# A change to a kernel

A Trainium2 kernel in raw Bass. Each change is traced through the code before it is run; then its result is given, and at the end why.

## The inputs

From the reference program:

~~~python
D_MODEL = 2048
BATCH = 1
SEQ = 256
DEPTH = 1
GRID_W = 64
CTX_LEN = 256
MIX_WIDTH = D_MODEL
DA_HEADS = 8
DA_QK_DIM = 64
DA_V_DIM = 2 * DA_QK_DIM
DA_WIDTH = DA_HEADS * DA_V_DIM
NA_HEADS = 8
NA_HEAD_DIM = 128
NA_WIDTH = NA_HEADS * NA_HEAD_DIM
NA_WIN_ROWS = 8
NA_WIN_COLS = 16
Q_BLOCK = 128
ROPE_BASE = 10000.0
NORM_EPS = 1e-6
SUBLN_EPS = 1e-5
IN_COLS = 4 * DA_WIDTH + 4 * NA_WIDTH
NA_OFF = 4 * DA_WIDTH
CHUNK = 64
D_MIX = D_MODEL
D_CONV = D_MIX // 2
D_MLSTM = D_MIX - D_CONV
CONV_K = 3
M_HEADS = 8
M_HEAD_DIM = D_MLSTM // M_HEADS
D_IN = 3 * D_CONV + 4 * D_MLSTM + 2 * M_HEADS
PEER_HEADS = 8
N_KEYS = 128
N_EXPERTS = N_KEYS * N_KEYS
PEER_TOPK = 16
PEER_QDIM = 256
PEER_HALF = PEER_QDIM // 2
PEER_BLOCK = 128
ALPHA = (2 * DEPTH) ** 0.25
BETA = (8 * DEPTH) ** -0.25
LN_EPS = 1e-5
_drawn_inputs = setup_inputs
def setup_inputs(seed=0):
    out = dict(first_inputs(seed))
    for name, value in second_inputs(seed + 1).items():
        if name != "x":
            out[name + "_2"] = value
    return out
def setup_inputs(seed=0):
    import zlib
    import numpy as np
    out = dict(_drawn_inputs(seed))
    spreads = {}
    factors = {'norm_g': 8.0,
     'b_mod': 3.572,
     'lam_q1': 8.0,
     'lam_k1': 8.0,
     'lam_q2': 3.851,
     'lam_k2': 8.0,
     'subln_g': 8.0,
     'rpb': 8.0,
     'ln_in_b_2': 4.67,
     'conv_b_2': 8.0,
     'mh_norm_g_2': 5.159,
     'ln1_b_2': 5.065,
     'ln2_b_2': 5.616}
    for name, (base, spread) in spreads.items():
        noise = np.random.default_rng([zlib.crc32(name.encode()), seed]).standard_normal(out[name].shape)
        drawn = base * np.exp(spread * noise) if base else spread * noise
        out[name] = __import__('jax').numpy.asarray(drawn.astype(out[name].dtype))
    for name, factor in factors.items():
        out[name] = (out[name] * factor).astype(out[name].dtype)
    return out
~~~

## The kernel

This version passes the check below. Parts that the changes do not touch are left out, as marked.

~~~python
import concourse.bass as bass
from concourse import mybir
from contextlib import ExitStack, contextmanager
T = 256
D = 2048
P = 128
KT = D // P
TT = T // P
WA = 1024
HEADS = 8
SLAB = 1024
LAMBDA_INIT = 0.2
MASKED = -1e30
ALPHA = 2 ** 0.25
N_KEYS = 128
TOPK = 16
N_MOD, N_WIN_A, N_WIN_B, N_OUT, N_WIN2, N_OUT2, N_WQ, N_U, N_V = 96, 64, 64, 32, 112, 32, 32, 256, 256
NRAW = 4
# ... lines 19 to 23 left out
def loop(eng, count, step=1):
    with eng.Fori(0, count // step) as i:
        yield i * step if step > 1 else i
def peer_block_kernel(nc, io):
    F, R = mybir.dt.float32, mybir.dt.float32r
# ... lines 29 to 37 left out
    def sem(name):
        used.append(nc.alloc_semaphore(name=name))
        return used[-1]
# ... lines 41 to 51 left out
    with ctx:
# ... lines 53 to 55 left out
        w_hi = [keep(f"w_hi{i}", [P, SLAB], R) for i in range(2)]
        w_lo = [keep(f"w_lo{i}", [P, SLAB], R) for i in range(2)]
        raw_ready = [lasting_sem(f"raw_ready{i}") for i in range(NRAW)]
        hi_ready = lasting_sem("hi_ready")
        lo_ready = lasting_sem("lo_ready")
        multiplied = lasting_sem("multiplied")
        HALVES = [slice(0, SLAB // 2), slice(SLAB // 2, SLAB)]
        def halves(reg, m):
            return 2 * m if reg is None else reg * 2 + 2 * m
        def past(reg, n, scale=1):
            return n if reg is None else (reg if scale == 1 else reg * scale) + n
        def pairs(eng, before, body, items=2 * HEADS):
# ... lines 68 to 74 left out
        def wait_multiplied(eng, reg, n):
            eng.wait_ge(multiplied, halves(reg, n) + 4)
# ... lines 77 to 97 left out
        def round_slab(act, reg, m):
            raw_wait(act, (reg, m))
            for x, half in enumerate(HALVES):
                act.wait_ge(multiplied, halves(reg, m) + (x + 1))
                act.activation(w_hi[m % 2][:, half], raw[:, m % NRAW, half], ACT.Copy).then_inc(hi_ready, 1)
        def split_slab(dve, reg, m):
            for x, half in enumerate(HALVES):
                dve.wait_ge(hi_ready, halves(reg, m) + (x + 1))
                dve.tensor_tensor(w_lo[m % 2][:, half], raw[:, m % NRAW, half], w_hi[m % 2][:, half].bitcast(F),
                                  ALU.subtract).then_inc(lo_ready, 1)
# ... lines 108 to 113 left out
        def feature_slab(pe, out, reg, m, half, x_hi, x_lo, cols):
            for k in range(8):
# ... lines 116 to 118 left out
                kk = 8 * half + k
                last = mm3(pe, out, (w_hi[m % 2][:, c], w_lo[m % 2][:, c]),
                           (x_hi[:, kk, cols], x_lo[:, kk, cols]), kk == 0, kk == KT - 1)
                if k % 4 == 3:
                    last.then_inc(multiplied, 1)
        def token_slab(pe, outs, reg, m, g, x_hi, x_lo):
            for k in range(2):
                pe.wait_ge(lo_ready, halves(reg, m) + (k + 1))
                c = slice(k * 512, (k + 1) * 512)
                kk = 2 * g + k
# ... lines 129 to 132 left out
                last.then_inc(multiplied, 1)
        PS = ctx.enter_context(nc.psum_tensor("PS", [P, 8, 512], F))
# ... lines 135 to 149 left out
        def chain(eng, name):
            if name not in chains:
                chains[name] = [sem(name), 0]
# ... lines 153 to 184 left out
        def transposed_round(act, done, dst_hi, rounded, banks=(0, 1)):
            for b in range(KT // 2):
                act.wait_ge(done, b + 1)
                act.activation(dst_hi[:, 2 * b:2 * b + 2, :], PS[:, banks[b % 2], :], ACT.Copy).then_inc(rounded, 1)
# ... lines 189 to 196 left out
        def norm_stats(dve, step, y, t, asked):
# ... lines 198 to 201 left out
            dve.tensor_scalar(mv[:, t, 2:3], mv[:, t, 1:2], 1e-5, None, ALU.add).then_inc(asked, 1)
# ... lines 203 to 207 left out
        with ExitStack() as first:
# ... lines 209 to 222 left out
            with ExitStack() as ph:
# ... lines 224 to 238 left out
                x_in = [sem(f"x_in{i}") for i in range(4)]
                c_in = sem("c_in")
                exp_c, silu_c, cc_round, cc_split, sq, rms_asked, rms_given, normed = (
                    sem(n) for n in ("exp_c", "silu_c", "cc_round", "cc_split", "sq", "rms_asked", "rms_given", "normed"))
                tr, tr_out, row_free, row_in, mod_tr, mod_out, lam_asked, lam_given, affine, x_round = (
                    sem(n) for n in ("tr", "tr_out", "row_free", "row_in", "mod_tr", "mod_out", "lam_asked", "lam_given",
                                     "affine", "x_round"))
                tr_outv = sem("tr_outv")
                with stage() as blk:
# ... lines 248 to 264 left out
                    def _(act):
# ... lines 266 to 271 left out
                        act.activation(cc_hi[:, :, :], cc[:, :, :, :].rearrange("p k w c -> p k (w c)"), ACT.Copy).then_inc(cc_round, 1)
                        round_slab(act, None, 0)
                        def copy_row(reg, tile):
                            wait_multiplied(act, None if reg is None else reg * 16, 8 * tile + 8)
                            act.wait_ge(row_free, tile + 1 if reg is None else reg * 2 + (tile + 1))
                            act.activation(mod_row[:, tile % 2, :], PS[:, 6 + tile % 2, :], ACT.Copy).then_inc(row_in, 1)
                        act.sem_inc(row_free, 2)
# ... lines 279 to 291 left out
                        for k in range(0, KT, 2):
                            act.wait_ge(tr, k + 1)
                            act.activation(xT[:, k, :], PS[:, k % 4, :], ACT.Copy).then_inc(tr_out, 1)
# ... lines 295 to 301 left out
                        with loop(act, 2) as q:
                            def upper(k):
                                act.wait_ge(affine, q * 8 + (k + 1))
                                act.activation(x_hi[:, q * 8 + k, :], xT[:, q * 8 + k, :], ACT.Copy).then_inc(x_round, 1)
# ... lines 306 to 313 left out
                    def _(dve):
# ... lines 315 to 350 left out
                        dve.tensor_reduce(lam[:, 0:2], lamp[:, :, :], X, ALU.add).then_inc(lam_asked, 1)
# ... lines 352 to 366 left out
                        with loop(dve, 2) as q:
                            for g in range(16):
                                split_slab(dve, q * 16, 64 + g + 1)
                                if g % 2:
                                    k = g // 2
                                    kk = q * 8 + k
                                    for w in range(2):
                                        part = xT[:, kk, w * T:(w + 1) * T]
# ... lines 375 to 380 left out
                    def _(pe):
                        pe.sem_inc(multiplied, 4)
                        pe.wait_ge(cc_split, 1)
                        def mod_pair(reg, pair):
                            for u in range(2):
# ... lines 386 to 388 left out
                                for g in range(8):
                                    m = 8 * tile + g
                                    for k in range(2):
                                        pe.wait_ge(lo_ready, halves(None if reg is None else reg * 16, m) + (k + 1))
                                        c = slice(k * 512, (k + 1) * 512)
                                        kk = 2 * g + k
                                        mm3(pe, PS[:, 6 + u, :], (cc_hi[:, kk, :], cc_lo[:, kk, :]),
                                            (w_hi[m % 2][:, c], w_lo[m % 2][:, c]), kk == 0, kk == KT - 1).then_inc(multiplied, 1)
                        def mod_transposes(reg, pair):
                            for u in range(2):
# ... lines 399 to 406 left out
                                pe.sem_inc(row_free, 1)
# ... lines 408 to 421 left out
            def project(half_name, q_sb, k_sb, v_sb, g_sb, rope, nxt, ph, more_loads):
                n = half_name
                m0 = base[n]
                src = src_a if n == "a" else src_b
                acc_free, copied, permuted, perm_free = (sem(f"{x}_{n}") for x in ("acc_free", "copied", "permuted", "perm_free"))
                staged = buf(f"staged_{n}", [P, 2, T], F, ph)
                roped = buf(f"roped_{n}", [P, 2, 2, T], F, ph)
                with stage() as blk:
# ... lines 430 to 438 left out
                    def _(act):
                        act.sem_inc(acc_free, 2)
                        for part, dst, width in ((0, q_sb, T), (1, k_sb, 2 * T)):
                            m1 = m0 + 16 * part
                            with loop(act, HEADS, 2) as j:
                                for u in range(2):
# ... lines 445 to 447 left out
                                    if not rope:
                                        act.activation(dst[:, j + u, :], PS[:, u, 0:width], ACT.Copy).then_inc(acc_free, 1)
                                        continue
                                    act.wait_ge(perm_free, j + (8 * part + u + 1))
                                    if part:
                                        act.activation(dst[:, j + u, T:2 * T], PS[:, u, T:2 * T], ACT.Copy)
                                    act.activation(staged[:, u, :], PS[:, u, 0:T], ACT.Copy).then_inc(acc_free, 1)
# ... lines 455 to 465 left out
                    def _(dve):
                        if rope:
                            dve.sem_inc(perm_free, 2)
                        step = chain(dve, f"dve_{n}")
                        rotated = sem(f"rotated_{n}")
                        for part, dst in ((0, q_sb), (1, k_sb)):
                            m1 = m0 + 16 * part
                            with loop(dve, HEADS, 2) as j:
                                for s in range(4):
                                    split_slab(dve, j * 2, m1 + s + 1)
                                for u in range(2 if rope else 0):
                                    dve.wait_ge(permuted, j + (8 * part + u + 1))
                                    dve.tensor_tensor(roped[:, u, 0, :], staged[:, u, :], cos_t, ALU.mult)
                                    dve.tensor_tensor(roped[:, u, 1, :], PS[:, 2 + u, 0:T], sin_t, ALU.mult).then_inc(rotated, 1)
                                    dve.wait_ge(rotated, j + (8 * part + u + 1))
# ... lines 481 to 485 left out
                    def _(pe):
                        for part, cols in ((0, slice(0, T)), (1, slice(0, 2 * T))):
                            m1 = m0 + 16 * part
                            with loop(pe, HEADS, 2) as j:
                                for u in range(2):
                                    pe.wait_ge(acc_free, j + (8 * part + u + 1))
                                    for half in range(2):
                                        feature_slab(pe, PS[:, u, cols], j * 2, m1 + 2 * u + half, half, x_hi, x_lo, cols)
                                for u in range(2 if rope else 0):
                                    pe.wait_ge(acc_free, j + (8 * part + u + 3))
                                    pe.matmul(PS[:, 2 + u, 0:T], perm, staged[:, u, :], start=True, stop=True)\
                                      .then_inc(permuted, 1)
                        for part, nt in ((2, 4), (3, 2)):
                            for c in range(2):
                                m1 = m0 + 16 * part + 8 * c
                                if part == 2 and c == 1:
                                    pe.wait_ge(acc_free, 18)
# ... lines 503 to 509 left out
            def attend_a(q_sb, k_sb, v_sb, g_sb, ph):
# ... lines 511 to 521 left out
                (head_in, scores, mx, nm, exps, recips, recl, p1s, attn, attnT, attnT_sb, pv, o_out, o_squared, sub_g_in,
                 weighted, mean, root, root_r) = (
                    sem("a_" + x) for x in names)
                blank = sem("a_blank")
                with stage() as blk:
# ... lines 527 to 549 left out
                    def _(pe):
# ... lines 551 to 561 left out
                        def start():
                            pe.sem_inc(o_out, 2)
# ... lines 564 to 583 left out
                    def _(dve):
# ... lines 585 to 590 left out
                        def weigh(reg, e):
# ... lines 592 to 599 left out
                            dve.scalar_tensor_tensor(at_[:, t, :], pr[t][:, 0, :], sm[:, t, 6:7], pr[t][:, 1, :],
                                                     ALU.mult, ALU.add).then_inc(attn, 1)
# ... lines 602 to 613 left out
                        part = (1.0 - LAMBDA_INIT) ** 2
# ... lines 615 to 626 left out
                    def _(act):
# ... lines 628 to 634 left out
                        def item(reg, e):
                            t = e % 2
                            act.wait_ge(attnT, past(reg, e + 1, 2))
                            act.activation(atT[:, t, :], PS[:, 4 + t, :], ACT.Copy).then_inc(attnT_sb, 1)
# ... lines 639 to 644 left out
                            act.activation(o_a[:, t, feats], PS[:, 6 + t, 0:P], ACT.Copy).then_inc(o_out, 1)
                            if reg is not None or e + 2 < 2 * HEADS:
                                exponentials(reg, e + 2)
                        def start():
                            exponentials(None, 0)
                            exponentials(None, 1)
                            act.sem_inc(o_squared, 1)
# ... lines 652 to 654 left out
            def attend_b(q_sb, k_sb, v_sb, g_sb, bias, ph):
# ... lines 656 to 661 left out
                head_in, scores, biased, mx, exps, recips, attnT, attnT_sb, pv, o_out = (
                    sem("b_" + x) for x in names)
                scale = float(P) ** -0.5
                with stage() as blk:
# ... lines 666 to 677 left out
                    def _(pe):
# ... lines 679 to 686 left out
                        def start():
                            pe.sem_inc(o_out, 2)
# ... lines 689 to 731 left out
                    def _(act):
# ... lines 733 to 738 left out
                        def item(reg, e):
                            t = e % 2
                            act.wait_ge(attnT, past(reg, e + 1, 2))
                            act.activation(atT[:, t, :], PS[:, 4 + t, :], ACT.Copy).then_inc(attnT_sb, 1)
# ... lines 743 to 754 left out
            for n in ("a", "b"):
                with ExitStack() as ph:
# ... lines 757 to 761 left out
                    if n == "b":
                        bias = buf("bias", [P, TT, HEADS, T], F, ph)
                        bias_in = sem("bias_in")
# ... lines 765 to 787 left out
            with ExitStack() as ph:
# ... lines 789 to 795 left out
                tr, rnd, cp, diag_made, gate_mm, gate_out, xin, gated, resid, squared, asked, given, prod = (
                    sem(x + "_1") for x in ("tr", "rnd", "cp", "diag_made", "gate_mm", "gate_out", "xin", "gated", "resid",
                                            "squared", "asked", "given", "prod"))
                m0 = base["out"]
                with stage() as blk:
# ... lines 801 to 812 left out
                    def _(pe):
                        both = [o_a, o_b]
                        for b in range(KT // 2):
                            if b >= 2:
                                pe.wait_ge(cp, b - 1)
                            for k in range(2):
                                for t in range(TT):
                                    kk = 2 * b + k
# ... lines 821 to 837 left out
                    def _(act):
                        for b in range(KT // 2):
                            act.wait_ge(tr, b + 1)
                            act.activation(oc_hi[:, 2 * b:2 * b + 2, :], PS[:, b % 2, :].rearrange("p (k t) -> p k t", k=2),
                                           ACT.Copy).then_inc(rnd, 1)
                        for q in range(4):
                            act.wait_ge(gate_mm, 4 * q + 4)
                            act.activation(gate_b[:, q * 512:(q + 1) * 512], PS[:, 2 + q % 2, :], ACT.Copy).then_inc(gate_out, 1)
# ... lines 846 to 861 left out
                    def _(dve):
# ... lines 863 to 873 left out
                        dve.sem_inc(gated, 2)
                        dve.wait_ge(gate_out, 4)
                        dve.wait_ge(xin, 64)
                        with loop(dve, 4, 2) as c:
                            for u in range(2):
                                for g in range(8):
                                    split_slab(dve, c * 8, m0 + 8 * u + g + 1)
                                wait_multiplied(dve, c * 8, m0 + 8 * u + 8)
# ... lines 882 to 891 left out
                        def mean_square(t):
                            dve.wait_ge(squared, t + 1)
                            dve.tensor_scalar(mv[:, t, 2:3], mv[:, t, 5:6], 1.0 / D, 1e-6, ALU.mult, ALU.add).then_inc(asked, 1)
# ... lines 895 to 919 left out
        with ExitStack() as ph:
            h_hi = buf2("h_hi", [P, KT, T], R, ph)
            h_lo = buf2("h_lo", [P, KT, T], R, ph)
# ... lines 923 to 930 left out
            tr, rnd, cp, par_in, wg_round, wg_split, gates_done, zeroed, c_copied, conv, conv_free, acc_free, vo_free = (
                sem(x + "_2") for x in ("tr", "rnd", "cp", "par_in", "wg_round", "wg_split", "gates_done", "zeroed", "c_copied",
                                        "conv", "conv_free", "acc_free", "vo_free"))
            m0 = base["in2"]
            with stage() as blk:
# ... lines 936 to 948 left out
                def _(pe):
# ... lines 950 to 958 left out
                    with loop(pe, 2 * HEADS, 2) as j:
                        for u in range(2):
                            pe.wait_ge(acc_free, j + (u + 1))
                            for half in range(2):
                                feature_slab(pe, PS[:, 6 + u, 0:T], j * 2, m0 + 48 + 2 * u + half, half, h_hi, h_lo, slice(0, T))
                    pe.wait_ge(acc_free, 2 * HEADS + 1)
# ... lines 965 to 985 left out
                def _(act):
                    transposed_round(act, tr, h_hi, rnd, banks=(6, 7))
                    act.sem_inc(acc_free, 2)
                    act.wait_ge(par_in, 48)
                    act.activation(wg_hi[:, :, :], wg[:, :, :], ACT.Copy).then_inc(wg_round, 1)
                    with loop(act, HEADS, 2) as j:
                        for u in range(2):
                            for s in range(6):
                                round_slab(act, j * 6, m0 + 6 * u + s + 1)
                            wait_multiplied(act, j * 6, m0 + 6 * u + 4)
                            act.wait_ge(conv_free, j * 3 + (3 * u + 3))
                            act.activation(c_sb[:, u, :], PS[:, 3 * u + 1, 0:T], ACT.Copy).then_inc(c_copied, 1)
                    for part, dst in ((0, q2), (1, k2)):
                        with loop(act, HEADS, 2) as j:
                            for u in range(2):
                                for s in range(2):
                                    round_slab(act, j * 2, m0 + 48 + 16 * part + 2 * u + s + 1)
                                wait_multiplied(act, j * 2, m0 + 48 + 16 * part + 2 * u + 2)
                                act.activation(dst[:, j + u, :], PS[:, 6 + u, 0:T], ACT.Copy).then_inc(acc_free, 1)
# ... lines 1005 to 1019 left out
                def _(dve):
# ... lines 1021 to 1024 left out
                    dve.sem_inc(conv_free, 6)
                    dve.wait_ge(zeroed, 1)
                    split_slab(dve, None, m0 + 1)
                    with loop(dve, HEADS, 2) as j:
                        for u in range(2):
# ... lines 1030 to 1032 left out
                            wait_multiplied(dve, j * 6, m0 + 6 * u + 6)
# ... lines 1034 to 1039 left out
                            dve.tensor_scalar(y, z[:, u, 2:T + 2], tap(2), tap(3), ALU.mult, ALU.add).then_inc(conv, 1)
                            dve.wait_ge(conv, j * 6 + (n + 2))
                            dve.scalar_tensor_tensor(y, z[:, u, 1:T + 1], tap(1), y, ALU.mult, ALU.add).then_inc(conv, 1)
                            dve.wait_ge(conv, j * 6 + (n + 3))
                            dve.scalar_tensor_tensor(y, z[:, u, 0:T], tap(0), y, ALU.mult, ALU.add).then_inc(conv, 1)
# ... lines 1045 to 1065 left out
        with ExitStack() as ph:
# ... lines 1067 to 1080 left out
            (g_abs, g_exp, g_ln, g_dve, g_tr, g_rows, g_b, g_em, g_trb, g_col, par_in, head_in, scores, tri, exps, wts, nums,
             num_sb, dens, hms, o_gate, centred, asked, given, ymr, tr, rnd, cp, neg_made) = (
                sem(x + "_3") for x in ("g_abs", "g_exp", "g_ln", "g_dve", "g_tr", "g_rows", "g_b", "g_em", "g_trb", "g_col",
# ... lines 1084 to 1086 left out
            with stage() as blk:
# ... lines 1088 to 1105 left out
                def _(act):
# ... lines 1107 to 1112 left out
                    act.activation(row[:, 0:2, :], PS[0:HEADS, 7, :].rearrange("p (a t) -> p a t", a=2), ACT.Copy).then_inc(g_rows, 1)
# ... lines 1114 to 1116 left out
                    act.activation(colb[:, :, :, :].rearrange("p t a h -> p (t a h)"), PS[:, 7, 0:32], ACT.Copy).then_inc(g_col, 1)
# ... lines 1118 to 1126 left out
                    def item(reg, e):
                        w = e % 2
                        act.wait_ge(nums, past(reg, e + 1))
                        act.activation(num[:, w, :, :], PS[:, 4 + w, 0:2 * (P + 1)].rearrange("p (t e) -> p t e", t=2),
                                       ACT.Copy).then_inc(num_sb, 1)
# ... lines 1132 to 1139 left out
                    for b in range(4):
                        act.wait_ge(tr, b + 1)
                        act.activation(mix_hi[:, 8 + 2 * b:10 + 2 * b, :], PS[:, b % 2, :].rearrange("p (k t) -> p k t", k=2),
                                       ACT.Copy).then_inc(rnd, 1)
                @blk.tensor
                def _(pe):
# ... lines 1146 to 1177 left out
                    def start():
                        pe.sem_inc(hms, 2)
# ... lines 1180 to 1192 left out
                def _(dve):
# ... lines 1194 to 1208 left out
                    dve.tensor_tensor(row[:, 6, :], row[:, 4, :], row[:, 2, :], ALU.add).then_inc(g_b, 1)
# ... lines 1210 to 1215 left out
                    def mask(reg, e):
# ... lines 1217 to 1219 left out
                        dve.tensor_tensor(ee[:, w, 2, :], PS[:, 2 + w, P:T], tri_m, ALU.add).then_inc(tri, 1)
# ... lines 1221 to 1257 left out
                    dve.tensor_scalar(hv[:, :, 2], hv[:, :, 1], 1e-5, None, ALU.add).then_inc(asked, 1)
# ... lines 1259 to 1275 left out
        with ExitStack() as ph:
            par = [buf2(f"parb{i}", [P, D], F, ph) for i in range(2)]
            par_in, acc_free, resid, asked, given, ready = (
                sem(x + "_4") for x in ("par_in", "acc_free", "resid", "asked", "given", "ready"))
            m0 = base["out2"]
            with stage() as blk:
# ... lines 1282 to 1293 left out
                def _(pe):
                    with loop(pe, 4, 2) as c:
                        for u in range(2):
                            pe.wait_ge(acc_free, c + (u + 1))
# ... lines 1298 to 1308 left out
                def _(dve):
                    step = chain(dve, "dve_out2")
                    dve.sem_inc(acc_free, 2)
                    with loop(dve, 4, 2) as c:
                        for u in range(2):
                            for g in range(8):
                                split_slab(dve, c * 8, m0 + 8 * u + g + 1)
                            wait_multiplied(dve, c * 8, m0 + 8 * u + 8)
                            for t in range(TT):
                                hh = h_buf[:, t, ds(c * 512 + u * 512, 512)]
                                i = dve.scalar_tensor_tensor(hh, hh, ALPHA, PS[:, 2 * u + t, :], ALU.mult, ALU.add)
                            i.then_inc(acc_free, 1)
                    dve.wait_ge(acc_free, 6)
                    dve.wait_ge(par_in, 32)
                    for t in range(TT):
                        norm_stats(dve, step, h_buf, t, asked)
                    for t in range(TT):
                        norm_apply(dve, step, h_buf, t, given, 0, par[0], par[1]).then_inc(ready, 1)
        second.close()
        top = ExitStack()
# ... lines 1329 to 1341 stand in the diff
            dve.wait_ge(tk, count)
            carry(dve)
            for t in range(TT):
                if k == 0:
                    i = dve.max(t8[:, t, 0:8], src[t])
                elif k == 1:
                    dve.max_index(i8[:, t, 0:8], t8[:, t, 0:8], src[t])
                    i = dve.match_replace(rest[:, t, 0:n], t8[:, t, 0:8], src[t], -3.0e38)
                elif k == 2:
                    i = dve.max(t8[:, t, 8:16], rest[:, t, 0:n])
# ... lines 1352 to 1354 left out
        with ExitStack() as ph:
            sv = nc.alloc_sbuf_tensor_at("sv", [P, TT, 2 * HEADS, TOPK], F, offset=pick_at)
            wj_at = nc.sbuf_base
            si = buf3("si", [P, TT, 2 * HEADS, TOPK], F, ph)
            spot = buf3("spot", [P, TT, HEADS, TOPK], U32, ph)
# ... lines 1360 to 1362 left out
            gs = buf3("gs", [P, TT, HEADS, 2], F, ph)
            eid = nc.alloc_sbuf_tensor_at("eid", [P, TT, 2, HEADS, TOPK], F, offset=pick_at + 3 * 2 * T * 4)
            place = buf3("place", [P, TT], F, ph)
            t8 = buf3("t8", [P, TT, TOPK], F, ph)
            i8 = buf3("i8", [P, TT, TOPK], U32, ph)
            eq = nc.alloc_sbuf_tensor_at("eq", [P, TT, 2, 256], F, offset=pick_at + 2 * T * 4)
            rest, cand = eq[:, :, 0, :], eq[:, :, 1, :]
            abu = buf3("abu", [P, TT, 2, TOPK], U32, ph)
            abf = buf3("abf", [P, TT, 2, TOPK], F, ph)
            keys = nc.alloc_sbuf_tensor_at("keys", [P, 2 * HEADS, N_KEYS], F, offset=wt_at)
            qp = nc.alloc_sbuf_tensor_at("qp", [P, 2, T], F, offset=wt_at + 2 * HEADS * N_KEYS * 4)
            tr, rnd, cp, keys_in, q_free, s_done, s_free, tk_q = (
                sem(x + "_5") for x in ("tr", "rnd", "cp", "keys_in", "q_free", "s_done", "s_free", "tk_q"))
            q0 = base["wq"]
            tk, sh, g_exp, g_ready, scattered, acc_free = (
                sem(x + "_u") for x in ("tk", "sh", "g_exp", "g_ready", "scattered", "acc_free"))
            g_in = [sem(f"g_in{i}") for i in range(GB)]
            weighed, wj_round, wj_split, late_in, asked, given, ready, out_done = (
# ... lines 1381 to 1391 stand in the diff
                    sp.dma_start(keys[:, :, :], io["keys"]).then_inc(keys_in, 16)
                    load_slabs(sp, src_wq, base["wq"], NRAW, N_WQ)
                    load_slabs(sp, src_u, base["u"], 0, NRAW)
                    load_slabs(sp, src_u, base["u"], NRAW, N_U)
                    load_slabs(sp, src_v, base["v"], 0, NRAW)
                    load_slabs(sp, src_v, base["v"], NRAW, N_V)
                    for t in range(TT):
                        sp.wait_ge(ready, t + 1)
                        sp.dma_start(io["out"][t * P:(t + 1) * P, :], hb[:, t, :]).then_inc(out_done, 16)
                    sp.wait_ge(out_done, 32)
                @blk.gpsimd
                def _(pool):
                    clear_last_stage(pool)
                    pool.wait_ge(g_blanked, 16)
                    for h in range(HEADS):
                        pool.wait_ge(g_ready, h // GH + 1)
                        for k in range(TOPK):
                            for t in range(TT):
                                pool.indirect_dma_start(g_dram, bass.IndirectOffsetOnAxis(spot[:, t, h, k:k + 1], 0),
                                                        gt[:, t, h, k:k + 1], None, compute_op=ALU.add).then_inc(scattered, 16)
# ... lines 1412 to 1420 stand in the diff
                    def fetch(reg, n):
# ... lines 1422 to 1427 stand in the diff
                        weigh(None, n)
                        pool.wait_ge(weighed, n + 2)
                        fetch(None, n + 2 * GB)
                    wait_multiplied(pool, None, v0)
                    pool.wait_ge(h_stored, 16)
                    pool.dma_start(hb[:, :, :], h_dram).then_inc(late_in, 16)
                    for i, name in enumerate(("ln2_g", "ln2_b")):
                        pool.dma_start(par[i][:, :], bcast(io[name])).then_inc(late_in, 16)
                    with loop(pool, N_KEYS - 4 * GB, 2 * GB) as j:
                        for n in range(2 * GB, 4 * GB, 2):
                            weigh(j, n)
                            pool.wait_ge(weighed, j + (n + 2))
                            fetch(j, n + 2 * GB)
                    for n in range(N_KEYS - 2 * GB, N_KEYS, 2):
                        weigh(None, n)
                @blk.tensor
                def _(pe):
                    transpose_in(pe, h_buf, None, cp, tr, banks=(0, 1))
                    pe.wait_ge(cp, 8)
                    def query(reg, n):
                        r2 = None if reg is None else reg * 2
# ... lines 1449 to 1451 left out
                    def score(reg, n):
                        pe.wait_ge(q_free, n + 3 if reg is None else reg + (n + 3))
                        pe.wait_ge(s_free, n + 1 if reg is None else reg + (n + 1))
                        for t in range(TT):
                            last = pe.matmul(PS[:, 4 + n % 2, t * N_KEYS:(t + 1) * N_KEYS], qp[:, n % 2, t * P:(t + 1) * P],
# ... lines 1457 to 1459 left out
                    query(None, 1)
                    pe.wait_ge(keys_in, 16)
                    score(None, 0)
                    with loop(pe, 2 * HEADS - 2, 2) as j:
                        for u in range(2):
                            query(j, 2 + u)
                            score(j, 1 + u)
                    score(None, 2 * HEADS - 1)
                    def experts(reg, j):
                        pe.wait_ge(acc_free, j + 1 if reg is None else reg + (j + 1))
# ... lines 1470 to 1478 stand in the diff
                        for c in range(2):
                            pe.wait_ge(lo_ready, halves(None if j is None else j * 2, m) + (c + 1))
                            col = slice(c * 512, (c + 1) * 512)
                            for t in range(TT):
                                tok = slice(t * P, (t + 1) * P)
                                last = mm3(pe, PS[:, 4 * t + 2 * a + c, :], (wj_hi[n % 2][:, tok], wj_lo[n % 2][:, tok]),
                                           (w_hi[m % 2][:, col], w_lo[m % 2][:, col]), first, last_one)
                            last.then_inc(multiplied, 1)
                    expert_slab(None, v0, 0, 0, True, False)
                    pe.wait_ge(acc_free, N_KEYS + 2)
# ... lines 1489 to 1491 left out
                    with loop(pe, N_KEYS - 4, 2) as j:
# ... lines 1493 to 1498 left out
                def split_weights(act, dve, j, u):
                    n = u if j is None else j + u
                    if act is not None:
                        act.wait_ge(weighed, n // 2 * 2 + 2 if j is None else j + 2)
                        wait_multiplied(act, None if j is None else j * 2, v0 - 4 + 2 * u + 2)
                        act.activation(wj_hi[u % 2][:, :], wt[:, n, :], ACT.Copy).then_inc(wj_round, 1)
# ... lines 1505 to 1509 left out
                def _(act):
                    transposed_round(act, tr, h_hi, rnd, banks=(0, 1))
                    act.sem_inc(q_free, 2)
                    with loop(act, 2 * HEADS, 2) as j:
                        for u in range(2):
# ... lines 1515 to 1517 left out
                            act.activation(qp[:, u, :], PS[:, 2 + u, 0:T], ACT.Copy).then_inc(q_free, 1)
                    def experts(reg, j):
                        r2 = None if reg is None else reg * 2
                        for s in range(2):
                            round_slab(act, r2, m0 + 2 * j + s + 1)
                        wait_multiplied(act, r2, m0 + 2 * j + 2)
                        act.activation(wt[:, j if reg is None else reg + j, :], PS[:, 6 + j % 2, 0:T], ACT.Gelu).then_inc(acc_free, 1)
                    def gate_exp(b):
                        act.wait_ge(sh, GH * (b + 1))
                        heads = slice(GH * b, GH * (b + 1))
                        act.activation(gt[:, :, heads, :], gt[:, :, heads, :], ACT.Exp).then_inc(g_exp, 1)
                        act.preload_act_table(ACT.Gelu)
                    def walk(first, last):
                        with loop(act, last - first, 2) as j:
                            for u in range(2):
                                experts(j, first + u)
                    act.preload_act_table(ACT.Gelu)
                    act.sem_inc(acc_free, 2)
                    walk(0, J1 // 2 + 2)
# ... lines 1537 to 1543 stand in the diff
                            for s in range(2):
                                if not (last and u == 1 and s == 1):
                                    round_slab(act, None if j is None else j * 2, v0 + 2 * u + s + 1)
                    with loop(act, N_KEYS - 2, 2) as j:
                        pair(j, False)
                    for u in range(2):
                        split_weights(act, None, None, N_KEYS - 2 + u)
                        for s in range(2 - u):
                            round_slab(act, None, v0 + 2 * (N_KEYS - 2 + u) + s + 1)
                    for t in range(TT):
# ... lines 1554 to 1556 left out
                def _(dve):
                    transposed_split(dve, h_hi, h_lo, rnd, cp, banks=(0, 1))
                    dve.sem_inc(s_free, 2)
                    dve.sem_inc(tk_q, 1)
# ... lines 1561 to 1563 left out
                    def rank(reg, n):
                        r2 = None if reg is None else reg * 2
# ... lines 1566 to 1573 left out
                        dve.sem_inc(s_free, 1)
# ... lines 1575 to 1641 left out
                    def finish(b):
# ... lines 1643 to 1649 left out
                        for t in range(TT):
                            dve.tensor_scalar(row(spot, t), row(eid[:, :, 0], t), float(T), place[:, t:t + 1], ALU.mult, ALU.add)
                        dve.wait_ge(g_exp, b + 1)
                        step(dve.tensor_reduce(gs[:, :, heads, 0], gt[:, :, heads, :], X, ALU.add))
# ... lines 1654 to 1656 left out
                                                  gs[:, t, heads, 1:2].broadcast_to([P, GH, TOPK]), ALU.mult)
                        i.then_inc(g_ready, 1)
                    step(dve.tensor_tensor(eq[:, 0, 0, 0:P], ident, cst[:, C_IOTA:C_IOTA + P], ALU.mult))
                    step(dve.tensor_reduce(place[:, 0:1], eq[:, 0, 0, 0:P], X, ALU.add))
                    step(dve.tensor_scalar(place[:, 1:2], place[:, 0:1], float(P), None, ALU.add))
                    dve.sem_inc(tk, 1)
                    with loop(dve, GH + 1) as h:
                        picks(h, 0)
                    finish(0)
                    with loop(dve, GH - 1) as h:
# ... lines 1667 to 1675 stand in the diff
                            for s in range(2):
                                split_slab(dve, j * 2, v0 + 2 * u + s + 1)
                    for u in range(2):
                        split_weights(None, dve, None, N_KEYS - 2 + u)
                        for s in range(2 - u):
                            split_slab(dve, None, v0 + 2 * (N_KEYS - 2 + u) + s + 1)
                    dve.wait_ge(late_in, 48)
                    wait_multiplied(dve, None, v0 + N_V)
                    for t in range(TT):
                        for c in range(4):
                            hh = hb[:, t, c * 512:(c + 1) * 512]
                            i = dve.scalar_tensor_tensor(hh, hh, ALPHA, PS[:, 4 * t + c, :], ALU.mult, ALU.add)
# ... lines 1688 to 1727 left out
def lay_out(i):
# ... lines 1729 to 1732 left out
    half = lambda o: np.concatenate([feature_slabs(w_in[:, o:o + 2 * WA]), token_slabs(w_in[:, o + 2 * WA:o + 4 * WA])])
# ... lines 1734 to 1770 left out
~~~

## The check

Each version is built for the chip and then run in the instruction-level simulator with its race detector on. The run must end, and the outputs must be finite and agree with the reference within bounds. A version can fail by a data race, a semaphore race, a deadlock, NaN or inf, wrong values, a read of memory that it has not written, or a refusal by the build. The simulator fills memory that was never written with NaN and refuses most reads of bytes that still belong to an earlier tile.

## Change 1, to the kernel above

~~~diff
--- before.py
+++ after.py
@@ -1329,13 +1329,13 @@
         ctx.enter_context(top)
         def buf3(name, shape, dt=F, where=top):
             return where.enter_context(nc.sbuf_tensor(name, shape, dt))
-        GB = 4
+        GB = 2
         pick_at = nc.sbuf_base
-        pick = buf3("pick", [P, GB, 2 * T])
+        pick = buf3("pick", [P, 4, 2 * T])
         hT = top.enter_context(ExitStack())
         h_hi_at = nc.sbuf_base
-        h_hi = buf3("h2_hi", [P, KT, T], R, hT)
-        h_lo = buf3("h2_lo", [P, KT, T], R, hT)
+        h_both = buf3("h2", [P, KT, 2, T], R, hT)
+        h_hi, h_lo = h_both[:, :, 0, :], h_both[:, :, 1, :]
         wt_at = nc.sbuf_base
         wt = buf3("wt", [P, N_KEYS, T])
         def top_step(dve, k, src, n, tk, count):
@@ -1381,11 +1381,14 @@
                 sem(x + "_6") for x in ("weighed", "wj_round", "wj_split", "late_in", "asked", "given", "ready", "out_done"))
             hb = nc.alloc_sbuf_tensor_at("hb", [P, TT, D], F, offset=h_hi_at)
             par = [nc.alloc_sbuf_tensor_at(f"parc{i}", [P, D], F, offset=h_hi_at + (TT + i) * D * 4) for i in range(2)]
+            low_out, gelued = (sem(x + "_u") for x in ("low_out", "gelued"))
+            part = pick[:, GB:2 * GB, :].rearrange("p a (b t) -> p (a b) t", b=2)
             m0 = base["u"]
             v0 = base["v"]
             HEAD_SLABS = 8
             GH = HEADS // 2
             J1 = HEADS * HEAD_SLABS // 2
+            JW = J1 + 2
             with stage() as blk:
                 @blk.sync
                 def _(sp):
@@ -1412,9 +1415,9 @@
                         pool.wait_ge(scattered, 16 * TT * TOPK * (h + 1))
                     def weigh(reg, n):
                         b = n // 2 % GB
-                        pool.wait_ge(acc_free, past(reg, n + 4))
+                        pool.wait_ge(gelued, max(JW, n + 2) if reg is None else reg + (n + 2))
                         wait_multiplied(pool, None if reg is None else reg * 2, v0 + 2 * n - 16)
-                        pool.wait_ge(g_in[b], past(reg, 16 * (n // (2 * GB) + 1), 2))
+                        pool.wait_ge(g_in[b], past(reg, 16 * (n // (2 * GB) + 1), 8 // GB))
                         two = wt[:, n:n + 2, :] if reg is None else wt[:, ds(reg + n, 2), :]
                         pool.tensor_tensor(two, two, pick[:, b, :].rearrange("p (j t) -> p j t", j=2), ALU.mult)\
                             .then_inc(weighed, 2)
@@ -1422,6 +1425,7 @@
                         two = g_by_row[:, n:n + 2, :] if reg is None else g_by_row[:, ds(reg + n, 2), :]
                         pool.dma_start(pick[:, n // 2 % GB, :].rearrange("p (j t) -> p j t", j=2), two)\
                             .then_inc(g_in[n // 2 % GB], 16)
+                    pool.wait_ge(acc_free, JW + 2)
                     for n in range(0, 2 * GB, 2):
                         fetch(None, n)
                     for n in range(0, 2 * GB, 2):
@@ -1470,9 +1474,28 @@
                         r2 = None if reg is None else reg * 2
                         for half in range(2):
                             feature_slab(pe, PS[:, 6 + j % 2, 0:T], r2, m0 + 2 * j + half, half, h_hi, h_lo, slice(0, T))
-                    with loop(pe, N_KEYS, 2) as j:
+                    def experts_wide(reg, j):
+                        pe.wait_ge(acc_free, past(reg, j + 1))
+                        r2 = None if reg is None else reg * 2
+                        for half in range(2):
+                            m = m0 + 2 * j + half
+                            for k in range(8):
+                                if k % 4 == 0:
+                                    pe.wait_ge(lo_ready, halves(r2, m) + (k // 4 + 1))
+                                c = slice(k * P, (k + 1) * P)
+                                kk = 8 * half + k
+                                pe.matmul(PS[:, 6 + j % 2, :], w_hi[m % 2][:, c], h_both[:, kk, :, :].rearrange("p a t -> p (a t)"),
+                                          start=(kk == 0), stop=False)
+                                last = pe.matmul(PS[:, 6 + j % 2, 0:T], w_lo[m % 2][:, c], h_hi[:, kk, :],
+                                                 start=False, stop=(kk == KT - 1))
+                                if k % 4 == 3:
+                                    last.then_inc(multiplied, 1)
+                    with loop(pe, JW, 2) as j:
                         for u in range(2):
                             experts(j, u)
+                    with loop(pe, N_KEYS - JW, 2) as j:
+                        for u in range(2):
+                            experts_wide(j, JW + u)
                     def expert_slab(j, m, n, a, first, last_one):
                         if a == 0:
                             pe.wait_ge(wj_split, past(j, n + 1))
@@ -1537,7 +1560,26 @@
                     gate_exp(0)
                     walk(J1 // 2 + 2, J1 + 2)
                     gate_exp(1)
-                    walk(J1 + 2, N_KEYS)
+                    def wide(reg, j):
+                        r2 = None if reg is None else reg * 2
+                        for s in range(2):
+                            round_slab(act, r2, m0 + 2 * j + s + 1)
+                        wait_multiplied(act, r2, m0 + 2 * j + 2)
+                        act.wait_ge(acc_free, past(reg, j + 1))
+                        act.activation(part[:, j % 2, :], PS[:, 6 + j % 2, T:2 * T], ACT.Copy).then_inc(low_out, 1)
+                    def gelu(reg, j):
+                        act.wait_ge(acc_free, past(reg, j + 3))
+                        act.activation(wt[:, past(reg, j), :], part[:, 2 + j % 2, :], ACT.Gelu).then_inc(gelued, 1)
+                    act.sem_inc(gelued, JW)
+                    act.wait_ge(g_ready, 2)
+                    wide(None, JW)
+                    wide(None, JW + 1)
+                    gelu(None, JW)
+                    with loop(act, N_KEYS - JW - 2, 2) as j:
+                        for u in range(2):
+                            wide(j, JW + 2 + u)
+                            gelu(j, JW + 1 + u)
+                    gelu(None, N_KEYS - 1)
                     def pair(j, last):
                         for u in range(2):
                             split_weights(act, None, j, u)
@@ -1667,9 +1709,15 @@
                         picks(h, GH + 1)
                     dve.wait_ge(tk, HEADS * per + 1)
                     finish(1)
-                    with loop(dve, N_U - HEADS * HEAD_SLABS - 4, NRAW) as i:
-                        for s in range(NRAW):
-                            split_slab(dve, i, m0 + HEADS * HEAD_SLABS + 4 + s + 1)
+                    def add_low(reg, j):
+                        dve.wait_ge(low_out, past(reg, j - JW + 1))
+                        dve.wait_ge(gelued, past(reg, j - 1))
+                        dve.tensor_tensor(part[:, 2 + j % 2, :], PS[:, 6 + j % 2, 0:T], part[:, j % 2, :], ALU.add).then_inc(acc_free, 1)
+                    with loop(dve, N_KEYS - JW, 2) as j:
+                        for u in range(2):
+                            for s in range(2):
+                                split_slab(dve, j * 2, m0 + 2 * (JW + u) + s + 1)
+                            add_low(j, JW + u)
                     with loop(dve, N_KEYS - 2, 2) as j:
                         for u in range(2):
                             split_weights(None, dve, j, u)
~~~

### Trace

1. The hunks in order.
 - `GB = 2` with `pick` fixed at 4 rows; one tensor `h_both` [P, KT, 2, T] replaces `h2_hi`/`h2_lo`, and `h_hi`/`h_lo` become strided views.
 - New semaphores `low_out` and `gelued`; `part` is the upper half of `pick`; `JW = 34`.
 - Pool: `weigh` waits on `gelued`, the `g_in` scale becomes `8 // GB`, and one wait on `acc_free` precedes the fetches.
 - PE: `experts` runs for 34 items, then `experts_wide` for 94, on banks 6 and 7.
 - ACT: `wide` and `gelu` replace the last walk.
 - DVE: the split loop gains `add_low`.

2. Layout of `pick`. A row is 2·T·4 = 2048 bytes, and 4 rows give 8192, as before. `sv` takes 0–2047, `eq` 2048–6143, `eid` 6144–8191. `part` is rows 2 and 3, bytes 4096–8191, seen as 4 tiles of 1024 bytes; the merge of `(a b)` is contiguous. Could `wide` overwrite a live `eq` or `eid`? ACT first runs `act.wait_ge(g_ready, 2)`. `g_ready` rises once per `finish`, on its last instruction, after `spot` was formed from `eid`. The second value therefore follows DVE's last use in `finish(1)`. `add_low` writes tiles 2 and 3 from DVE itself, behind its wait on `low_out`, which ACT raises only after `g_ready` 2. Pool fetches touch rows 0 and 1 only, after the scatter waits.

3. Layout of `h_both`: 16·2·256·4 = 32768 bytes, equal to the two old tensors. `hb` (16 KiB) and two `par` (8 KiB each) still fit over it, and the load into `hb` still follows `wait_multiplied(pool, None, v0)`, after PE's last read of h.

4. Are the views legal where h is filled? `transposed_round` writes `dst_hi[:, 2 * b:2 * b + 2, :]`, now [P, 2, 256] with row step 512 elements, from `PS[:, banks[b % 2], :]`, [P, 512]. The shapes already differed in the passing code, with equal element counts; the step is new. An operand is described by its own steps and counts on the chip, and the walk order gives k then t on both sides. Whether the builder's shape check depends on a mergeable destination is not shown. `transposed_split` is left out. Indexing an AP again is already done with `rest[:, t, 0:n]`. This remains a small open risk.

5. `experts_wide`. The moving operand `h_both[:, kk, :, :]` merges to 512 contiguous columns, hi then lo, one 2 KiB bank. At kk = 0 `start=True` clears the bank's bits and overwrites all 512 columns. The second matmul into `0:T` has `start=False` and adds. Nothing else starts a group in that bank until kk = 15. Columns 0–255 hold w_hi·h_hi + w_lo·h_hi, columns 256–511 hold w_hi·h_lo; their sum is the three-product result. The upper columns never see `stop=True`; the Trainium skill's page on PSUM says the last flag has no observable effect on hardware. `multiplied` rises at k = 3 and 7, twice per slab, as in `feature_slab`.

6. Slab counts. The old DVE loop began at m0+64+4+1 = m0+69. The new one starts at m0+2·34+1 = m0+69 and ends with j = 92, u = 1, s = 1: m0+2·127+2 = m0+256 = `v0`; the old end was also 256. ACT's `wide(None, 34)` rounds 69 and 70; the preceding walk ended at item 33 with 67 and 68. `wide` at j = 90, u = 1 is item 127, rounding 255 and 256. Gelu covers 34, then 35 to 126 in the loop, then 127.

7. `acc_free`. `sem_inc` gives 2 and items 0–33 give 34: value 36. DVE then gives 94, ending at 130 = `N_KEYS + 2`, the value PE needs before bank 6/7 reuse. PE item j waits j+1: item 34 needs 35 (item 32 evacuated); item 36 needs 37, which is `add_low(34)`; item 127 needs 128, `add_low(125)`. That DVE read itself follows ACT's read of the same bank through `low_out`, so both readers have left before PE rewrites it. Can DVE's increments stand in for ACT's? `add_low(34)` needs `low_out` 1, from an ACT instruction later than all its `acc_free` increments on a strict FIFO engine, so the sources are ordered.

8. Could ACT and DVE collide in a bank? `wide(j)` reads after `wait_multiplied` for item j; `add_low(j)` reads after `low_out` = j−33. `add_low(j-1)` uses the other bank. `add_low` takes one PSUM input and one SBUF input, which is legal for VectorE.

9. Reuse of `part`. `wide(j)` writes tile j%2 after `acc_free` ≥ j+1, meaning `add_low(j-2)` finished reading. For 34 and 35 the wait is already met and nothing precedes. `add_low(j)` writes tile 2+j%2 after `gelued` ≥ j−1. `gelued` is 34 from `sem_inc`, then 35 after item 34; so j = 36 waits 35, exactly `gelu(34)`. `gelu(j)` waits j+3, which is `add_low(j)` done.

10. Is there a cycle? ACT order: wide(j−1), gelu(j−2), wide(j), gelu(j−1). DVE: splits 2j−1 and 2j, add_low(j−1), splits 2j+1 and 2j+2, add_low(j). `wide(j)` rounds 2j+1 and 2j+2 before its wait; round 2j+2 needs slab 2j multiplied, which needs split 2j (already done) and `acc_free` j+1 = add_low(j−2), also done. Split 2j+1 follows add_low(j−1), which needs low_out of wide(j−1) and gelu(j−3), both earlier in ACT. So every wait points backwards. At the first trip ACT waits for `g_ready` 2; DVE reaches it through `finish(1)`, needing `g_exp` 2 that `gate_exp(1)` gave earlier.

11. Pool. `sem_inc(gelued, 34)` is not a completion signal for items 0–33, per the Trainium skill's PSUM page on sequencer instructions. The added `pool.wait_ge(acc_free, JW + 2)` reaches 36 only after item 33's activation completes, so `wt[0:34]` is written. Later pairs wait n+2; the last, n = 126, waits 128 = 34+94. `g_in`: at reg 0, n = 4, b = 0 needs 32; each trip advances reg 4 and the slot by 16, and 4·4 = 16. Last trip reg = 116 weighs 120 and 122 and fetches 124 and 126; the tail for n = 124 needs 16·32 = 512, and slot 0 has had 32 fetches. `weighed` j+n+2 orders each refill, and it ends at 128.

12. Tables: `gate_exp` preloads Gelu, while Copy is a filler in every set by the Trainium skill's ScalarE page, so alternating them is safe.

13. No fault appears. The riskiest new access is ACT and DVE both reading banks 6/7 before PE's reuse; `low_out` followed by `acc_free` closes it. The open doubts are a builder check on the strided view in `transposed_round` and the unstopped half of the bank. The version is expected to pass.

Verdict before the run: it passes the check (chance of passing: 82 in 100).

### Result

The version passed the check. It also gave the right result on a Trainium2 chip.

## Why change 1 passed

A near version failed with a semaphore race:

~~~text
SemaphoreRace: Pool (I-13992) waits for semaphore $113 g_in0 >= 40, which can be met part-way through Pool (I-11570) (incremented it to 48): on hardware the wait may pass before all of it has landed.
~~~

From that version to this one:

~~~diff
--- before.py
+++ after.py
@@ -1418,5 +1418,5 @@
                         pool.wait_ge(gelued, max(JW, n + 2) if reg is None else reg + (n + 2))
                         wait_multiplied(pool, None if reg is None else reg * 2, v0 + 2 * n - 16)
-                        pool.wait_ge(g_in[b], past(reg, 16 * (n // (2 * GB) + 1), 2))
+                        pool.wait_ge(g_in[b], past(reg, 16 * (n // (2 * GB) + 1), 8 // GB))
                         two = wt[:, n:n + 2, :] if reg is None else wt[:, ds(reg + n, 2), :]
                         pool.tensor_tensor(two, two, pick[:, b, :].rearrange("p (j t) -> p j t", j=2), ALU.mult)\
~~~

The reduction of `GB` to 2 could most easily have broken the gather count in `weigh`. Pool's loop now steps by `2 * GB` = 4, and each trip fetches once into each slot, adding 16 to `g_in[b]`. The wait must therefore rise by 16 per trip. With `8 // GB` = 4 it does: for n = 4, slot 0 waits 32 at reg 0 and 48 at reg 4. After the loop, n = 124 waits 512, and slot 0 has had 32 fetches.

The near version differs only in this factor, which was 2. At reg 4 its wait is 32 + 8 = 40, exactly the message's `g_in0 >= 40`. The third fetch takes the semaphore from 32 to 48, so 40 falls inside one DMA's increment.

The deciding rule is in the message and in the Trainium skill's page on DMA: up to 16 engines finish independently, and only the full 16 means all data landed. A value of 40 could let Pool multiply by a partly landed `pick` row. With `GB = 4` the old factor 2 was right, since the step was 8 and 8·2 = 16.

The trace in hindsight. Step 11 decided it: "4·4 = 16" and "the tail for n = 124 needs 16·32 = 512" recount correctly and close the exact place where the near version failed. Step 13 named the shared reading of banks 6/7 as riskiest; the run supports its ordering, but the near version's fault lay in `g_in`. The result settles both open doubts: the strided view of step 4 builds, and the half of the bank without a stop flag gives right values, on the chip too. Step 2's order inside `finish` and step 10's first trip rest partly on left-out lines, as does step 4 for `transposed_split`.

To carry over. When a buffer count that sets a loop's step changes, recompute every DMA semaphore wait scaled by the loop register: it must rise per trip by 16 for each DMA into that slot, so that each wait lands on a whole completion.
